# Two mixer blocks with gated convolutional feed-forward layers over 1024 tokens

A Trainium2 kernel in Tile, and a series of changes to it. Each change is traced through the code, then its result is given.

The kernel handles 1024 tokens as two halves of 512, with features on the partitions. `unit` and `split` cut weights and activations into a high and a low float32r part, and `gemm` sums three products of them in PSUM tiles of tag `pm`; vector and scalar instructions evacuate these into tiles of a few tags with fixed slot counts. The mixers (`sgu`, `lru` and `rwkv` in block one, `s5` and `ret` in block two) are Python generators that exchange data with the projections through DRAM tiles such as `pd`, `yd` and `zd`. `weave` advances a mixer or `s5_prep` between the steps of a projection or `ffn`, and so fixes the code order in which the two are traced. The framework adds the semaphores from the recorded tile accesses, and a tile's slot is passed on once its last access is done.

## The inputs

The reference program's inputs, by name, type and shape:

~~~text
x: float32 [1, 1024, 1024]
c: float32 [1, 1024]
w_mod: float32 [1, 1024, 6144]
b_mod: float32 [1, 6144]
norm_mix: float32 [1, 1024]
w_in: float32 [1, 1024, 2688]
w_out: float32 [1, 1024, 1024]
sgu_ln_g: float32 [1, 256]
sgu_ln_b: float32 [1, 256]
sgu_w: float32 [1, 4, 128, 128]
sgu_b: float32 [1, 4, 128]
lru_conv_w: float32 [1, 4, 384]
lru_conv_b: float32 [1, 384]
lru_w_a: float32 [1, 6, 64, 64]
lru_b_a: float32 [1, 384]
lru_w_x: float32 [1, 6, 64, 64]
lru_b_x: float32 [1, 384]
lru_lambda: float32 [1, 384]
rwkv_mu: float32 [1, 1408]
rwkv_w0: float32 [1, 384]
rwkv_w2: float32 [1, 64, 384]
rwkv_a0: float32 [1, 384]
rwkv_a2: float32 [1, 64, 384]
rwkv_g2: float32 [1, 128, 384]
rwkv_k_k: float32 [1, 384]
rwkv_k_a: float32 [1, 384]
rwkv_r_k: float32 [1, 6, 64]
rwkv_ln_w: float32 [1, 384]
rwkv_ln_b: float32 [1, 384]
norm_ffn: float32 [1, 1024]
ffn_w_up: float32 [1, 1024, 5632]
ffn_conv_w: float32 [1, 3, 2816]
ffn_conv_b: float32 [1, 2816]
ffn_w_down: float32 [1, 2816, 1024]
norm_final: float32 [1024]
w_in_2: float32 [1, 1024, 2048]
s5_lambda_re_2: float32 [1, 32, 64]
s5_lambda_im_2: float32 [1, 32, 64]
s5_b_re_2: float32 [1, 32, 64, 16]
s5_b_im_2: float32 [1, 32, 64, 16]
s5_c_re_2: float32 [1, 32, 16, 64]
s5_c_im_2: float32 [1, 32, 16, 64]
s5_d_2: float32 [1, 512]
s5_log_step_2: float32 [1, 32]
s5_glu_w_2: float32 [1, 512, 512]
s5_glu_b_2: float32 [1, 512]
s5_out_gain_2: float32 [1, 512]
ret_gn_gain_2: float32 [1, 512]
w_out_2: float32 [1, 1024, 1024]
ln1_g_2: float32 [1, 1024]
ln1_b_2: float32 [1, 1024]
ffn_w_up_2: float32 [1, 1024, 5632]
ffn_conv_w_2: float32 [1, 3, 2816]
ffn_conv_b_2: float32 [1, 2816]
ffn_w_down_2: float32 [1, 2816, 1024]
ln2_g_2: float32 [1, 1024]
ln2_b_2: float32 [1, 1024]
~~~

## The kernel

This version passes the check below. Parts that the changes do not touch are left out, as marked.

~~~python
import math
from contextlib import ExitStack
import numpy as np
import concourse.bass as bass
from concourse import mybir
F32 = mybir.dt.float32
F32R = mybir.dt.float32r
AF = mybir.ActivationFunctionType
ALU = mybir.AluOpType
PSUM = bass.MemoryType.PSUM
DRAM = bass.MemoryType.DRAM
P = 128
D = 1024
S = 1024
T = 512
KT = 8
FF = 22
GROUPS = [4, 4, 4, 4, 4, 2]
EPS = 1e-6
LN_EPS = 1e-5
GN_EPS = 64e-5
DECAY = -math.exp(-0.5)
ALPHA = 2.0 ** 0.25
_PAR = [
# ... lines 25 to 29 left out
    ("s5_d_2", 4), ("s5_glu_b_2", 4), ("s5_out_gain_2", 4), ("ret_gn_gain_2", 4),
    ("ln1_g_2", 8), ("ln1_b_2", 8), ("ffn_conv_w_2", 66), ("ffn_conv_b_2", 22),
    ("ln2_g_2", 8), ("ln2_b_2", 8),
]
PAR = {}
# ... lines 35 to 38 left out
NPAR = _o
def _constants():
# ... lines 41 to 44 left out
    def put(name, a):
        off[name] = (sum(c.shape[1] for c in cols), a.shape[1])
        cols.append(np.ascontiguousarray(a.astype(f)))
    put("ident", np.eye(P))
    head = (i[:, None] // 64) == (i[None, :] // 64)
    put("ones", np.ones((P, P)))
    put("hones", head * 1.0)
    put("center", np.eye(P) - head / 64.0)
# ... lines 53 to 66 left out
    put("causal", (i[:, None] <= i[None, :]) * 1.0)
    sm = np.ones((P, 64))
    sm[:, 0] = 0.0
    put("scanm", sm)
# ... lines 71 to 83 left out
def _rope():
    f = np.float32
    fr = np.power(f(10000.0), -np.arange(32, dtype=f) / f(32)).astype(f)
    a = (np.arange(S, dtype=f)[None, :] * np.tile(fr, 4)[:, None]).astype(f)
    return np.stack([np.cos(a), np.sin(a)]).astype(f)
RETC = _retention()
ROPE = _rope()
CONST, COFF = _constants()
def _fm(v):
    return np.ascontiguousarray(np.asarray(v).reshape(-1, P).T)
def _wtiles(w, order):
    k = w.shape[0] // P
    t = w.reshape(k, P, w.shape[1] // P, P).transpose(2, 1, 0, 3)
    return np.ascontiguousarray(t[order]).reshape(len(order), P, k * P)
# ... lines 98 to 106 left out
WIN_C = [19, 20, 13, 14, 15, 10, 16, 11, 17, 12, 18]
WIN_U = [0, 1]
WIN_B = [4, 5, 6, 7, 8, 9]
def layout(inp):
    g = {k: np.asarray(v) for k, v in inp.items()}
    A = {}
# ... lines 113 to 121 left out
    A["w_mod"] = np.ascontiguousarray(g["w_mod"][0])
    w = g["w_in"][0]
    A["w_in"] = _wtiles(w, WIN_C + WIN_U + WIN_B)
    A["w_inv"] = np.ascontiguousarray(
        w[:, 256:512].reshape(2, 4, P, 256).transpose(0, 2, 1, 3)).reshape(2, P, 1024)
# ... lines 127 to 166 left out
class K:
    def __init__(self, tc, A, ctx, dbg=None):
        self.tc, self.nc, self.A, self.ctx = tc, tc.nc, A, ctx
        self.dbgs = dbg or {}
        pool = lambda name, bufs=1, **k: ctx.enter_context(tc.tile_pool(name=name, bufs=bufs, **k))
        self.cst = pool("cst")
        self.xp = pool("xp", 10)
        self.ap = pool("ap", 32)
        self.wp = pool("wp", 3)
        self.gp = pool("gp", 5)
        self.mp = pool("mp", 8)
        self.dp = pool("dp", space=DRAM)
# ... lines 179 to 181 left out
        self.par_t = self.cst.tile([P, NPAR], F32, name="par")
        self.con_t = self.cst.tile([P, CONST.shape[1]], F32, name="con")
# ... lines 184 to 186 left out
    def par(self, name, j=0, n=1):
        o, k = PAR[name]
        return self.par_t[:, o + j:o + j + n]
    def con(self, name):
        o, k = COFF[name]
        return self.con_t[:, o:o + k]
    def small(self, n, name):
        return self.cst.tile([P, n], F32, name=name, tag=name)
    def m2(self, name="m2", w=512, dt=F32):
        return self.mp.tile([P, 520], dt, name=name, tag="m2")[:, 0:w]
    def m4(self, name="m4"):
        return self.mp.tile([P, 1024], F32, name=name, tag="m4", bufs=6)
    def mt(self, w, name, bufs=2):
        return self.mp.tile([P, w], F32, name=name, tag=name, bufs=bufs)
    def x4(self, n, w=512):
        return self.mp.tile([P, 520], F32, name=f"x4{n}", tag=f"x4{n}", bufs=1)[:, 0:w]
    def ps(self, name="px"):
        return self.px.tile([P, 512], F32, name=name, tag="px")
    def pmm(self, name="pm"):
        return self.pm.tile([P, 512], F32, name=name, tag="pm")
    def dram(self, shape, name):
        return self.dp.tile(shape, F32, name=name, tag=name)
    def dbg(self, name, ap):
        if name in self.dbgs:
            self.nc.sync.dma_start(self.dbgs[name], ap)
    def unit(self, src):
        nc = self.nc
        raw = self.wp.tile([P, 1024], F32, name="wr", tag="wr", bufs=2)
        nc.sync.dma_start(raw, src)
        h = self.wp.tile([P, 1024], F32R, name="wh", tag="wh")
        l = self.wp.tile([P, 1024], F32R, name="wl", tag="wl")
        nc.scalar.copy(h, raw)
        nc.vector.tensor_sub(l, raw, h.bitcast(F32))
        return h, l
    def split(self, src):
        nc = self.nc
        h = self.ap.tile([P, T], F32R, name="ah", tag="a")
        l = self.ap.tile([P, T], F32R, name="al", tag="a")
        nc.scalar.copy(h, src)
        nc.vector.tensor_sub(l, src, h.bitcast(F32))
        return h, l
    def mm3(self, ps, w, x, start, stop):
        mm = self.nc.tensor.matmul
        mm(ps, w[1], x[0], start=start, stop=False)
        mm(ps, w[0], x[1], start=False, stop=False)
        mm(ps, w[0], x[0], start=False, stop=stop)
    def gemm(self, u, xs, ps=None):
        ps = self.pmm() if ps is None else ps
        n = len(xs)
        for k, x in enumerate(xs):
            sl = slice(k * P, k * P + P)
            self.mm3(ps, (u[0][:, sl], u[1][:, sl]), x, k == 0, k == n - 1)
        return ps
    def rstd(self, sq, eps, n=1024.0):
        nc = self.nc
        ps = self.ps("st")
        for b in range(4):
            nc.tensor.matmul(ps[:, b:b + 1], sq[:, b * P:b * P + P], self.con("ones")[:, 0:1], start=True, stop=True)
        r = self.mt(4, "rs")
        nc.vector.tensor_scalar(r, ps[:, 0:4], 1.0 / n, eps, op0=ALU.mult, op1=ALU.add)
        nc.scalar.sqrt(r, r)
        nc.vector.reciprocal(r, r)
        dg = self.gp.tile([P, T], F32, name="dg", tag="cv")
        for b in range(4):
            nc.vector.tensor_scalar(dg[:, b * P:b * P + P], self.con("ident"), r[:, b:b + 1], None, op0=ALU.mult)
        pb = self.ps("rb")
        nc.tensor.matmul(pb, self.con("ones"), dg, start=True, stop=True)
        rb = self.gp.tile([P, T], F32, name="rb", tag="rb", bufs=1)
        nc.scalar.copy(rb, pb)
        return rb
    def sumsq(self, tiles):
        nc = self.nc
        acc = self.gp.tile([P, T], F32, name="sq", tag="sq", bufs=1)
        for k, x in enumerate(tiles):
            if k == 0:
                nc.scalar.square(acc, x)
            else:
                t = self.gp.tile([P, T], F32, name="sqt", tag="cv")
                nc.scalar.square(t, x)
                nc.vector.tensor_add(acc, acc, t)
        return acc
    def norm_mod(self, tiles, G, SH):
        nc = self.nc
        rb = self.rstd(self.sumsq(tiles), EPS)
        out = []
        for k, x in enumerate(tiles):
            t = self.gp.tile([P, T], F32, name="nt", tag="cv")
            nc.vector.scalar_tensor_tensor(t, x, G[:, k:k + 1], rb, op0=ALU.mult, op1=ALU.mult)
            h = self.ap.tile([P, T], F32R, name="ah", tag="a")
            l = self.ap.tile([P, T], F32R, name="al", tag="a")
            nc.scalar.activation(h, t, AF.Identity, bias=SH[:, k:k + 1])
            nc.vector.scalar_tensor_tensor(l, t, SH[:, k:k + 1], h.bitcast(F32), op0=ALU.add, op1=ALU.subtract)
            out.append((h, l))
        return out
    def mod_init(self):
        nc = self.nc
        self.cact = self.small(8, "cact")
        nc.scalar.activation(self.cact, self.par("c", 0, 8), AF.Silu)
        self.mod = self.small(48, "mod")
    def mod_chunk(self, m, eng):
        nc = self.nc
        acc = self.m4("macc")
        for k in range(KT):
            raw = self.wp.tile([P, 1024], F32, name="wm", tag="wr", bufs=2)
            nc.sync.dma_start(raw, self.A["w_mod"][k * P:k * P + P, m * 1024:(m + 1) * 1024])
            c = self.cact[:, k:k + 1]
            if k == 0:
                nc.vector.tensor_scalar(acc, raw, c, None, op0=ALU.mult)
            else:
                nc.vector.scalar_tensor_tensor(acc, raw, c, acc, op0=ALU.mult, op1=ALU.add)
            yield
        ps = self.ps("mod")
        for f in range(8):
            nc.tensor.matmul(ps[:, f:f + 1], acc[:, f * P:f * P + P], self.con("ones")[:, 0:1], start=True, stop=True)
        nc.vector.tensor_add(self.mod[:, m * 8:m * 8 + 8], ps[:, 0:8], self.par("b_mod", m * 8, 8))
        yield
    def gain(self, norm, sc, name):
        g = self.small(8, name)
        self.nc.vector.scalar_tensor_tensor(g, self.mod[:, sc * 8:sc * 8 + 8], 1.0, self.par(norm, 0, 8), op0=ALU.add, op1=ALU.mult)
        return g
    def consts1(self):
        nc, A = self.nc, self.A
        ld = lambda name, w: (lambda t: (nc.sync.dma_start(t, A[name]), t)[1])(self.cst.tile([P, w], F32, name=name, tag=name))
        self.sguw = ld("sgu_w", 512)
        self.sgub = ld("sgu_b", 256)
        self.gates = ld("gates", 768)
        self.lora = ld("lora", 768)
        w4 = self.sguw.rearrange("p (h t) -> p h t", h=4)
        nc.vector.tensor_mul(w4, w4, self.con("causal").unsqueeze(1).to_broadcast((P, 4, P)))
        for q in range(2):
            ps = self.ps("rsw")
            for h in range(2):
                nc.tensor.matmul(ps[64 * h:64 * h + 64, 0:P], self.con("ones")[:, 0:64], w4[:, 2 * q + h, :], start=True, stop=True)
            nc.vector.scalar_tensor_tensor(self.sgub[:, q * P:q * P + P], ps[:, 0:P], self.par("sgu_ln_b", q),
                                           self.sgub[:, q * P:q * P + P], op0=ALU.mult, op1=ALU.add)
        self.mu1 = self.small(11, "mu1")
        nc.vector.tensor_scalar(self.mu1, self.par("rwkv_mu", 0, 11), -1.0, 1.0, op0=ALU.mult, op1=ALU.add)
        self.ka1 = self.small(3, "ka1")
        nc.vector.tensor_scalar(self.ka1, self.par("rwkv_k_a", 0, 3), -1.0, 1.0, op0=ALU.mult, op1=ALU.add)
        lam = self.par("lru_lambda", 0, 3)
        a = self.small(3, "spa")
        nc.scalar.activation(a, lam, AF.Abs)
        nc.scalar.activation(a, a, AF.Exp, scale=-1.0)
        nc.scalar.activation(a, a, AF.Ln, bias=1.0)
        b = self.small(3, "spb")
        nc.vector.tensor_scalar(b, lam, -1.0, 0.0, op0=ALU.mult, op1=ALU.max)
        self.sp8 = self.small(3, "sp8")
        nc.vector.tensor_add(a, a, b)
        nc.vector.tensor_scalar(self.sp8, a, 8.0, None, op0=ALU.mult)
        self.sp8n = self.small(3, "sp8n")
        nc.vector.tensor_scalar(self.sp8n, a, -8.0, None, op0=ALU.mult)
        self.tail_c = self.small(11, "tail_c")
        self.tail_x = self.small(9, "tail_x")
        self.h_lru = self.small(3, "h_lru")
        self.state = [self.small(64, f"st{j}") for j in range(3)]
        for j in range(3):
            nc.vector.memset(self.state[j], 0.0)
        self.ttf = [self.small(512, f"ttf{n}") for n in range(2)]
        for n in range(2):
            nc.gpsimd.memset(self.ttf[n], 0.0)
        self.tails = {}
    def conv(self, ps, taps, bias, tail, half, out):
# ... lines 349 to 351 left out
        for d in range(1, n):
            nc.vector.scalar_tensor_tensor(out[:, d:], ps[:, :T - d], taps[d], out[:, d:], op0=ALU.mult, op1=ALU.add)
            if half:
                nc.vector.scalar_tensor_tensor(out[:, 0:d], tail[:, n - 1 - d:n - 1], taps[d], out[:, 0:d], op0=ALU.mult, op1=ALU.add)
        if not half:
            nc.scalar.copy(tail, ps[:, T - n + 1:T])
    def w_in(self, half, hs):
        nc, A = self.nc, self.A
        pd = self.dram([22, P, T], f"p{half}")
        self.pd = getattr(self, "pd", {})
        self.pd[half] = pd
        for i, tl in enumerate(WIN_C):
            ps = self.gemm(self.unit(A["w_in"][i]), hs)
            o = self.gp.tile([P, T], F32, name="pc", tag="cv")
            j = tl - 10
            nc.scalar.activation(o, ps, AF.Copy, scale=self.mu1[:, j:j + 1])
            mu = self.par("rwkv_mu", j)
            nc.vector.scalar_tensor_tensor(o[:, 1:], ps[:, :T - 1], mu, o[:, 1:], op0=ALU.mult, op1=ALU.add)
            if half:
                nc.vector.scalar_tensor_tensor(o[:, 0:1], self.tail_c[:, j:j + 1], mu, o[:, 0:1], op0=ALU.mult, op1=ALU.add)
            else:
                nc.scalar.copy(self.tail_c[:, j:j + 1], ps[:, T - 1:T])
            nc.sync.dma_start(pd[j], o)
            yield
        uv = [self.unit(A["w_inv"][n]) for n in range(2)]
        for b2 in range(2):
            ps = self.pmm()
            for b in range(2):
                sl = slice((2 * b2 + b) * P, (2 * b2 + b + 1) * P)
                for k in range(KT):
                    u, kk = uv[k // 4], k % 4
                    x = (hs[k][0][:, sl], hs[k][1][:, sl])
                    w = (u[0][:, kk * 256:kk * 256 + 256], u[1][:, kk * 256:kk * 256 + 256])
                    o = ps[:, b * 256:b * 256 + 256]
                    nc.tensor.matmul(o, x[1], w[0], start=k == 0, stop=False)
                    nc.tensor.matmul(o, x[0], w[1], start=False, stop=False)
                    nc.tensor.matmul(o, x[0], w[0], start=False, stop=k == KT - 1)
            v = self.gp.tile([P, T], F32, name="pv", tag="cv")
            nc.scalar.activation(v, ps, AF.Gelu_apprx_tanh)
            nc.sync.dma_start(pd[13 + b2], v)
            yield
        for n in range(2):
            ps = self.gemm(self.unit(A["w_in"][11 + n]), hs)
            u = self.gp.tile([P, T], F32, name="pu", tag="cv")
            nc.scalar.activation(u, ps, AF.Gelu_apprx_tanh)
            nc.sync.dma_start(pd[11 + n], u)
            yield
        for n in range(6):
            ps = self.gemm(self.unit(A["w_in"][13 + n]), hs)
            o = self.gp.tile([P, T], F32, name="pb", tag="cv")
            if n < 3:
                taps = [self.par("lru_conv_w", 3 * (3 - d) + n) for d in range(4)]
                self.conv(ps, taps, self.par("lru_conv_b", n), self.tail_x[:, 3 * n:3 * n + 3], half, o)
            else:
                nc.scalar.activation(o, ps, AF.Gelu_apprx_tanh)
            nc.sync.dma_start(pd[15 + n], o)
            yield
    def take(self, half, j, name="pt"):
        t = self.m2(name)
        self.nc.sync.dma_start(t, self.pd[half][j])
        return t
    def sgu(self, half, put):
        nc = self.nc
        w4 = self.sguw.rearrange("p (h t) -> p h t", h=4)
        vs = []
        for b2 in range(2):
            v = self.take(half, 13 + b2, "sv")
            vv = v.rearrange("p (b d) -> p b d", b=2)
            for b in range(2):
                st = self.mt(6, "bst")
                mv = self.mt(2, "bmv")
                nc.vector.bn_stats(st, vv[:, b])
                nc.vector.bn_aggr(mv, st)
                rr = self.mt(1, "brs")
                nc.vector.tensor_scalar(rr, mv[:, 1:2], LN_EPS, None, op0=ALU.add)
                nc.scalar.sqrt(rr, rr)
                nc.vector.reciprocal(rr, rr)
                nc.vector.tensor_scalar(vv[:, b], vv[:, b], mv[:, 0:1], rr, op0=ALU.subtract, op1=ALU.mult)
            vs.append(vv)
            yield
        for q in range(2):
            u = self.take(half, 11 + q, "su")
            ps = self.ps("sg")
            for n in range(4):
                for h in range(2):
                    hd = 2 * q + h
                    nc.tensor.matmul(ps[64 * h:64 * h + 64, n * P:n * P + P], vs[n // 2][:, n % 2, hd * 64:hd * 64 + 64],
                                     w4[:, hd, :], start=True, stop=True)
            t = self.m2("st")
            t3, p3 = (a.rearrange("p (n t) -> p n t", n=4) for a in (t, ps))
            nc.vector.scalar_tensor_tensor(t3, p3, self.par("sgu_ln_g", q),
                                           self.sgub[:, q * P:q * P + P].unsqueeze(1).to_broadcast((P, 4, P)),
                                           op0=ALU.mult, op1=ALU.add)
            nc.vector.tensor_mul(t, t, u)
            put(q, t)
            yield
    def lru(self, half, put):
        nc = self.nc
        for j in range(3):
            xr = self.take(half, 15 + j, "xr")
            g = []
            for n, bn in enumerate(("lru_b_a", "lru_b_x")):
                ps = self.ps("lg")
                nc.tensor.matmul(ps, self.gates[:, (3 * n + j) * P:(3 * n + j + 1) * P], xr, start=True, stop=True)
                t = self.m2("lgt")
                nc.scalar.activation(t, ps, AF.Sigmoid, bias=self.par(bn, j))
                g.append(t)
            r, i = g
            nc.vector.tensor_mul(i, i, xr)
            a = xr
            nc.scalar.activation(a, r, AF.Exp, scale=self.sp8n[:, j:j + 1])
            nc.scalar.activation(r, r, AF.Tanh, scale=self.sp8[:, j:j + 1])
            a2 = self.m2("a2")
            nc.scalar.square(a2, a)
            nc.vector.scalar_tensor_tensor(r, a2, 1.0, r, op0=ALU.add, op1=ALU.mult)
            nc.scalar.sqrt(r, r)
            nc.vector.tensor_mul(i, i, r)
            h = a2
            nc.vector.tensor_tensor_scan(h, a, i, self.h_lru[:, j:j + 1] if half else 0.0, op0=ALU.mult, op1=ALU.add)
            if not half:
                nc.vector.tensor_copy(self.h_lru[:, j:j + 1], h[:, T - 1:T])
            yg = self.take(half, 18 + j, "yg")
            nc.vector.tensor_mul(h, h, yg)
            put(2 + j, h)
            yield
    def rwkv(self, half, put):
        nc = self.nc
        mm = nc.tensor.matmul
        CH = 8
# ... lines 481 to 488 left out
        for j in range(3):
# ... lines 490 to 524 left out
            AR, BK = self.m4("AR"), self.m4("BK")
# ... lines 526 to 530 left out
            E = cm.rearrange("p (c e t) -> p c e t", c=4, e=2)
# ... lines 532 to 550 left out
            BT, UV, RX = self.m4("BT"), self.m4("UV"), self.m4("RX")
# ... lines 552 to 573 left out
            M = []
# ... lines 575 to 603 left out
            TT = self.m2("TT")
            TTv = TT.rearrange("p (u s t) -> p u s t", u=8, s=2)
            id32 = self.con("id32")
            i8 = id32.unsqueeze(1).to_broadcast((P, 8, 32))
            ps = self.ps("n0")
# ... lines 609 to 613 left out
            X = self.mt(256, "X", 2)
            Xv = X.rearrange("p (u t) -> p u t", u=8)
            b8 = lambda n: self.con(n).unsqueeze(1).to_broadcast((P, 8, 32))
            nc.vector.tensor_mul(Xv, pn, b8("lm0"))
            nc.vector.tensor_sub(TTv[:, :, 0], i8, Xv)
            for q in range(4):
                qs = slice(32 * q, 32 * q + 32)
                s, b = (0, q) if q < 2 else (1, q - 2)
                o = (64 if s == 0 else 0) + 32 * b
                for h in range(2):
                    nc.gpsimd.tensor_mul(TTv[qs, 4 * h:4 * h + 4, 1], M[h][qs, :, s, o:o + 32],
                                         self.con("lm0T")[qs].unsqueeze(1).to_broadcast((32, 4, 32)))
            nc.vector.tensor_sub(TTv[:, :, 1], i8, TTv[:, :, 1])
            yield
            for lv in range(1, 5):
# ... lines 629 to 634 left out
                X = self.mt(256, "X", 2)
# ... lines 636 to 648 left out
            F = self.ttf[j % 2]
# ... lines 650 to 656 left out
            for u, (h, c) in enumerate(blocks):
                for s in range(2):
                    q = 2 * s
                    o = 32 if s else 96
                    mm(pn[32 * q + 32:32 * q + 64, 0, u], M[h][32 * q:32 * q + 32, c, s, o:o + 32], TTv[32 * q:32 * q + 32, u, 0],
                       start=True, stop=True, tile_position=(32 * q, 32 * q + 32))
            X = self.mt(256, "X", 2)
# ... lines 664 to 675 left out
            W = self.m2("W")
# ... lines 677 to 689 left out
            MR = self.m4("MR")
            MR5 = MR.rearrange("p (c s n k) -> p c s n k", c=4, s=2, n=2)
            for s in range(2):
# ... lines 693 to 695 left out
                for c in range(4):
                    for h in range(2):
                        hs_ = slice(64 * h, 64 * h + 64)
                        mm(p4[hs_, c, 0], W3[rs, 4 * h + c], BT4[rs, c, s, 64 * h:64 * h + 64], start=True, stop=True)
                        mm(p4[hs_, c, 1], W3[rs, 4 * h + c], M[h][rs, c, s, 64 * s:64 * s + 64], start=True, stop=True)
                nc.vector.tensor_sub(MR5[:, :, s, 0], self.con("id64").unsqueeze(1).to_broadcast((P, 4, 64)), p4[:, :, 0])
                nc.vector.tensor_sub(MR5[:, :, s, 1], A4[:, :, 3 * s], p4[:, :, 1])
            yield
            SC = self.m2("SC")
            S3 = SC.rearrange("p (c v) -> p c v", c=CH)
            nc.vector.tensor_scalar(S3[:, 0], self.state[j], ef[:, CH:CH + 1], None, op0=ALU.mult)
            for ch in range(CH):
                c, s = ch // 2, 1 - ch % 2
                ps = self.ps("sc")
                for h in range(2):
# ... lines 711 to 713 left out
                    mm(ps[hs_, 0:64], MR5[hs_, c, s, 0], S3[hs_, ch], start=False, stop=True)
                dst = S3[:, ch + 1] if ch < CH - 1 else self.state[j]
                nc.vector.tensor_scalar(dst, ps[:, 0:64], ef[:, ch:ch + 1], None, op0=ALU.mult)
            yield
# ... lines 718 to 729 left out
            pv = self.ps("gn")
            mm(pv, self.con("hones"), t, start=True, stop=True)
            nc.vector.tensor_scalar(t, pv, 1.0 / 64, GN_EPS, op0=ALU.mult, op1=ALU.add)
            nc.scalar.sqrt(t, t)
            nc.vector.reciprocal(t, t)
            nc.vector.tensor_mul(y, y, t)
            nc.scalar.activation(y, y, AF.Identity, scale=self.par("rwkv_ln_w", j), bias=self.par("rwkv_ln_b", j))
            nc.vector.tensor_add(y, y, bv)
            pg = self.ps("g2")
            mm(pg, self.lora[:, 384 + j * P:384 + j * P + P], xg, start=True, stop=True)
            nc.vector.tensor_mul(y, y, pg)
            put(5 + j, y)
            yield
    def scan_mask(self):
        if not hasattr(self, "scm"):
            self.scm = self.small(512, "scm")
            self.nc.gpsimd.tensor_copy(self.scm.rearrange("p (c t) -> p c t", c=8),
                                       self.con("scanm").unsqueeze(1).to_broadcast((P, 8, 64)))
        return self.scm
    def mix1(self, half):
        yd = self.dram([8, P, T], f"y{half}")
        self.yd = getattr(self, "yd", {})
        self.yd[half] = yd
        def put(k, t):
            self.nc.sync.dma_start(yd[k], t)
        yield from self.sgu(half, put)
        yield from self.lru(half, put)
        yield from self.rwkv(half, put)
    def acts(self, src):
        out = []
        for k in range(KT):
            t = self.gp.tile([P, T], F32, name="ya", tag="cv")
            self.nc.sync.dma_start(t, src[k])
            out.append(self.split(t))
        return out
    def w_out1(self, half, ys, xs):
        nc = self.nc
        for f in range(8):
            ps = self.gemm(self.unit(self.A["w_out"][f]), ys)
            x = self.xp.tile([P, T], F32, name="x", tag="x")
            nc.sync.dma_start(x, self.A["xT"][f, :, half * T:half * T + T])
            nc.vector.scalar_tensor_tensor(x, ps, self.mod[:, 16 + f:17 + f], x, op0=ALU.mult, op1=ALU.add)
            xs.append(x)
            yield
    def ffn(self, blk, half, hs, acc):
        nc, A = self.nc, self.A
        sfx = "" if blk == 1 else "_2"
        up, down = A[f"up{blk}"], A[f"down{blk}"]
        tails = self.tails.setdefault(blk, self.small(44, f"ft{blk}"))
        first = 0
        un = 0
        pend = None
        def down_group(grp):
            nonlocal un
            n0, gs, gt = grp
            per = 8 // gs
            for uu in range(gs):
                u = self.unit(down[un])
                un += 1
                for q in range(per):
                    f = uu * per + q
                    ps = self.pmm()
                    for k in range(gs):
                        o = k * per * P + q * P
                        self.mm3(ps, (u[0][:, o:o + P], u[1][:, o:o + P]), gt[k], k == 0, k == gs - 1)
                    if blk == 1:
                        nc.vector.scalar_tensor_tensor(acc[f], ps, self.mod[:, 40 + f:41 + f], acc[f], op0=ALU.mult, op1=ALU.add)
                    elif n0 == 0:
                        nc.vector.scalar_tensor_tensor(acc[f], acc[f], ALPHA, ps, op0=ALU.mult, op1=ALU.add)
                    else:
                        nc.vector.tensor_add(acc[f], acc[f], ps)
                yield
        for gs in GROUPS:
            cvs = []
            for i in range(gs):
                n = first + i
                ps = self.gemm(self.unit(up[n]), hs)
                cv = self.gp.tile([P, T], F32, name="cv", tag="cv")
                taps = [self.par("ffn_conv_w" + sfx, 22 * (2 - d) + n) for d in range(3)]
                self.conv(ps, taps, self.par("ffn_conv_b" + sfx, n), tails[:, 2 * n:2 * n + 2], half, cv)
                nc.scalar.activation(cv, cv, AF.Silu)
                cvs.append(cv)
                yield
            gt = []
            for i in range(gs):
                n = first + i
                ps = self.gemm(self.unit(up[22 + n]), hs)
                nc.vector.tensor_mul(cvs[i], cvs[i], ps)
                gt.append(self.split(cvs[i]))
                yield
            if pend is not None:
                yield from down_group(pend)
            pend = (first, gs, gt)
            first += gs
        yield from down_group(pend)
    def s5_prep(self):
        nc, A = self.nc, self.A
        mul, add, sub = nc.vector.tensor_mul, nc.vector.tensor_add, nc.vector.tensor_sub
        NG = 32
        self.Ed, self.Gd, self.Fd = (self.dram([4, P, 1024], n) for n in ("s5E", "s5G", "s5F"))
        self.tab = self.dram([4, 3, P, 520], "s5t")
        sgn = self.con("sign")
        q = {}
        def sm(name):
            q[name] = self.cst.tile([P, NG], F32, name="s5" + name, tag="s5" + name)
            return q[name]
# ... lines 836 to 876 left out
        yield
        pw = self.m4("s5pw")
        PR, PI = (pw[:, 288 * n:288 * n + 288].rearrange("p (g k) -> p g k", k=9) for n in range(2))
        rv = self.m2("s5rv")
        QR, QI = (rv[:, 256 * n:256 * n + 256].rearrange("p (g k) -> p g k", k=8) for n in range(2))
# ... lines 882 to 893 left out
        yield
        bb = self.m4("s5bb")
        nc.sync.dma_start(bb, A["s5b"])
        gc = lambda t: t.rearrange("p (g c) -> p g c", g=NG)
        B1, B2 = gc(bb[:, 0:512]), gc(bb[:, 512:1024])
        Wb = self.m4("s5wb")
        W1, W2 = gc(Wb[:, 0:512]), gc(Wb[:, 512:1024])
        tm = self.m2("s5tm")
# ... lines 902 to 915 left out
        s5d = self.cst.tile([P, 8], F32, name="s5d", tag="s5d")
# ... lines 917 to 926 left out
        for b in range(4):
            gs = slice(8 * b, 8 * b + 8)
            E = self.m4("s5E")
# ... lines 930 to 946 left out
            for k0 in (1, 0):
                F = self.m4("s5F")
# ... lines 949 to 977 left out
        for b in range(4):
# ... lines 979 to 1002 left out
            yield
    def consts2(self):
        nc = self.nc
        self.s5x = self.small(32, "s5x")
        nc.gpsimd.memset(self.s5x, 0.0)
        self.retR = self.small(256, "retR")
        nc.gpsimd.memset(self.retR, 0.0)
    def w_in2(self, half, hs):
        nc, A = self.nc, self.A
        pd = self.dram([12, P, T], f"q{half}")
        ud = self.dram([2, P, 1024], f"u{half}")
        self.qd = getattr(self, "qd", {})
        self.ud = getattr(self, "ud", {})
        self.qd[half], self.ud[half] = pd, ud
        def tokens(cols):
            pss = [self.pmm() for _ in range(4)]
            for un in range(4):
                u = self.unit(A["w_in2t"][un])
                for b in range(4):
                    for kk in range(2):
                        k = 2 * un + kk
                        x = [cols(t, b) for t in hs[k]]
                        w = [t[:, kk * 512:kk * 512 + 512] for t in u]
                        nc.tensor.matmul(pss[b], x[1], w[0], start=k == 0, stop=False)
                        nc.tensor.matmul(pss[b], x[0], w[1], start=False, stop=False)
                        nc.tensor.matmul(pss[b], x[0], w[0], start=False, stop=k == KT - 1)
                yield pss
        uts = [self.m4("ut") for _ in range(2)]
        for f in range(4):
            ps = self.gemm(self.unit(A["w_in2"][8 + f]), hs)
            o = self.gp.tile([P, T], F32, name="pu", tag="cv")
            for b in range(2):
                nc.scalar.copy(o[:, b * 256:b * 256 + 256].rearrange("p (l h n) -> p l h n", l=2, h=4),
                               ps[:, b * 256:b * 256 + 256].rearrange("p (n h l) -> p l h n", n=32, h=4))
            pt = self.ps("ut")
            for i in range(4):
                nc.tensor.transpose(pt[:, i * P:i * P + P], o[:, i * P:i * P + P], self.con("ident"))
            for b in range(2):
                nc.scalar.copy(uts[b].rearrange("p (g l c) -> p l g c", g=32, l=2)[:, :, 8 * f:8 * f + 8],
                               pt[:, b * 256:b * 256 + 256].rearrange("p (l g c) -> p l g c", l=2, g=8))
            yield
        for b in range(2):
            u8 = self.m4("u8")
            nc.vector.transpose(u8, uts[b])
            nc.sync.dma_start(ud[b], u8)
        yield
        for n in range(4):
            ps = self.gemm(self.unit(A["w_in2"][n]), hs)
            o = self.gp.tile([P, T], F32, name="pq", tag="cv")
            nc.scalar.copy(o, ps)
            nc.sync.dma_start(pd[n], o)
            yield
        for pss in tokens(lambda t, i: t[:, i * P:i * P + P]):
            yield
        for b in range(4):
            o = self.gp.tile([P, T], F32, name="pv", tag="cv")
            nc.scalar.copy(o, pss[b])
            nc.sync.dma_start(pd[4 + b], o)
        for n in range(4):
            ps = self.gemm(self.unit(A["w_in2"][4 + n]), hs)
            o = self.gp.tile([P, T], F32, name="pg", tag="cv")
            nc.scalar.activation(o, ps, AF.Silu)
            nc.sync.dma_start(pd[8 + n], o)
            yield
    def s5(self, half, put):
# ... lines 1068 to 1070 left out
        for b in range(4):
            E, G, F = self.m4("E"), self.m4("G"), self.m4("F")
# ... lines 1073 to 1108 left out
            for g in range(8):
                o = ps[:, g * 64:g * 64 + 64]
                nc.tensor.matmul(o.rearrange("p (b n) -> p b n", b=2), G[:, g * P:g * P + P], uv[:, g], start=True, stop=False)
                nc.tensor.matmul(o, F[:, g * P:g * P + P], x3[:, g, 0:64], start=False, stop=True)
            y8 = self.m2("y8")
            nc.scalar.activation(y8, ps, AF.Gelu_apprx_tanh)
# ... lines 1115 to 1119 left out
            for i in range(4):
                nc.tensor.transpose(ps[:, i * P:i * P + P], yt[:, i * P:i * P + P], self.con("ident"))
            yf = self.x4(b)
            for i in range(2):
# ... lines 1124 to 1134 left out
        for f2 in range(2):
            u = self.unit(self.A["glu"][f2])
            for f in range(2):
# ... lines 1138 to 1142 left out
                z = self.gp.tile([P, T], F32, name="glz", tag="cv")
                nc.scalar.activation(z, ps, AF.Sigmoid, bias=self.par("s5_glu_b_2", n))
                mul(ys[n], ys[n], z)
            yield
        rb = self.rstd(self.sumsq(ys), LN_EPS, 512.0)
        for n in range(4):
            nc.vector.scalar_tensor_tensor(ys[n], ys[n], self.par("s5_out_gain_2", n), rb, op0=ALU.mult, op1=ALU.mult)
            put(n, ys[n])
        yield
    def ret(self, half, put):
        nc = self.nc
        mul, add, sub = nc.vector.tensor_mul, nc.vector.tensor_add, nc.vector.tensor_sub
        mm = nc.tensor.matmul
        pd = self.qd[half]
        ld = lambda src, name: (lambda t: (nc.sync.dma_start(t, src), t)[1])(self.m2(name))
        cos, sin = (ld(self.A["rope"][n, :, half * T:half * T + T], f"rope{n}") for n in range(2))
        rc = self.m4("retc")[:, 0:769]
        nc.sync.dma_start(rc, self.A["ret"])
        mask = rc[:, 0:512].rearrange("p (h t) -> p h t", h=4)
# ... lines 1162 to 1165 left out
        for n in range(2):
            a1, a2 = ld(pd[2 * n], "r1"), ld(pd[2 * n + 1], "r2")
            t = self.m4("rt")
            mul(t[:, 0:512], a2, sin)
            mul(t[:, 512:1024], a1, sin)
# ... lines 1171 to 1176 left out
        q, k = qk
        qx = self.m4("qx")
        for n in range(2):
            mul(v4(qx[:, n * 512:n * 512 + 512]), v4(q[n]), b4(xi))
        kt = self.m4("kt")
        for n in range(2):
            ps = self.ps("rk")
            for b in range(4):
                nc.tensor.transpose(ps[:, b * P:b * P + P], k[n][:, b * P:b * P + P], self.con("ident"))
            mul(v4(kt[:, n * 512:n * 512 + 512]), v4(ps), b4(zeta))
        yield
        vs = []
        for c2 in range(2):
            v = self.m4("rv")
            nc.sync.dma_start(v.rearrange("p (b x) -> p b x", b=2), pd[4 + 2 * c2:6 + 2 * c2].rearrange("b p x -> p b x"))
            v3 = v.rearrange("p (h e) -> p h e", h=8)
# ... lines 1193 to 1196 left out
        RS = self.m4("RS").rearrange("p (b n e) -> p b n e", b=4, n=2)
        carry = self.retR.rearrange("p (n e) -> p n e", n=2)
        nc.gpsimd.tensor_copy(RS[:, 0], carry)
        for b in range(4):
            ps = self.ps("rr")[:, 0:256].rearrange("p (n e) -> p n e", n=2)
            for h in range(4):
                hs = slice(32 * h, 32 * h + 32)
                for n in range(2):
                    mm(ps[hs, n], kt[:, n * 512 + b * P + 32 * h:n * 512 + b * P + 32 * h + 32], vs[b][:, h * P:h * P + P], start=True, stop=True)
            dst = RS[:, b + 1] if b < 3 else carry
            nc.vector.scalar_tensor_tensor(dst, RS[:, b], g128, ps, op0=ALU.mult, op1=ALU.add)
        yield
        for h in range(4):
# ... lines 1210 to 1225 left out
            pv = self.ps("rv")
            mm(pv, self.con("ones"), t, start=True, stop=True)
            nc.vector.tensor_scalar(t, pv, 1.0 / P, LN_EPS, op0=ALU.mult, op1=ALU.add)
            nc.scalar.sqrt(t, t)
# ... lines 1230 to 1234 left out
            yield
    def mix2(self, half):
        yd = self.dram([8, P, T], f"z{half}")
        self.zd = getattr(self, "zd", {})
        self.zd[half] = yd
        def put(k, t):
            self.nc.sync.dma_start(yd[k], t)
        yield from self.s5(half, put)
        yield from self.ret(half, put)
    def norm_final(self, half, xs):
        nc = self.nc
        xd = self.dram([8, P, T], f"xn{half}")
        self.xn = getattr(self, "xn", {})
        self.xn[half] = xd
        rb = self.rstd(self.sumsq(xs), EPS)
        out = []
        for k, x in enumerate(xs):
            t = self.gp.tile([P, T], F32, name="nt", tag="cv")
            nc.vector.scalar_tensor_tensor(t, x, self.par("norm_final", k), rb, op0=ALU.mult, op1=ALU.mult)
            nc.sync.dma_start(xd[k], t)
            out.append(self.split(t))
        return out
    def w_out2(self, half, ys, xs):
        nc = self.nc
        for f in range(8):
            ps = self.gemm(self.unit(self.A["w_out2"][f]), ys)
            x = self.xp.tile([P, T], F32, name="x", tag="x")
            nc.sync.dma_start(x, self.xn[half][f])
            nc.vector.scalar_tensor_tensor(x, x, ALPHA, ps, op0=ALU.mult, op1=ALU.add)
            xs.append(x)
            yield
    def layer_norm(self, xs, g, b):
        nc = self.nc
        acc = self.gp.tile([P, T], F32, name="sm", tag="sq", bufs=1)
        nc.vector.tensor_add(acc, xs[0], xs[1])
        for x in xs[2:]:
            nc.vector.tensor_add(acc, acc, x)
        ps = self.ps("mu")
        nc.tensor.matmul(ps, self.con("ones"), acc, start=True, stop=True)
        for x in xs:
            nc.vector.scalar_tensor_tensor(x, ps, -1.0 / 1024, x, op0=ALU.mult, op1=ALU.add)
        rb = self.rstd(self.sumsq(xs), LN_EPS)
        for k, x in enumerate(xs):
            nc.vector.scalar_tensor_tensor(x, x, self.par(g, k), rb, op0=ALU.mult, op1=ALU.mult)
            nc.scalar.activation(x, x, AF.Identity, bias=self.par(b, k))
def weave(main, fill, ratio):
    acc = 0.0
    for _ in main:
        acc += ratio
        while fill is not None and acc >= 1.0:
            acc -= 1.0
            if next(fill, "end") == "end":
                fill = None
    if fill is not None:
        for _ in fill:
            pass
def run(g):
    for _ in g:
        pass
def body(tc, A, out, dbg=None, upto=99):
    with ExitStack() as ctx:
        k = K(tc, A, ctx, dbg)
        nc = tc.nc
        k.mod_init()
        k.consts1()
        k.consts2()
        xload = lambda half: [(lambda t: (nc.sync.dma_start(t, A["xT"][f, :, half * T:half * T + T]), t)[1])(
            k.xp.tile([P, T], F32, name="x0", tag="x")) for f in range(8)]
        for m in (1, 0):
            run(k.mod_chunk(m, None))
        G1 = k.gain("norm_mix", 1, "G1")
        h = k.norm_mod(xload(0), G1, k.mod[:, 0:8])
        prep = k.s5_prep()
        weave(k.w_in(0, h), prep, 1.0)
        h = k.norm_mod(xload(1), G1, k.mod[:, 0:8])
        weave(k.w_in(1, h), k.mix1(0), 1.5)
        for m in (2, 4, 3, 5):
            run(k.mod_chunk(m, None))
        k.dbg("mod", k.mod)
        xa, xb = [], []
        run(k.w_out1(0, k.acts(k.yd[0]), xa))
        G2 = k.gain("norm_ffn", 4, "G2")
        h = k.norm_mod(xa, G2, k.mod[:, 24:32])
        weave(k.ffn(1, 0, h, xa), k.mix1(1), 0.6)
        run(k.w_out1(1, k.acts(k.yd[1]), xb))
        for n in range(8):
            k.dbg(f"x2_{n}", xa[n])
        h2a = k.norm_final(0, xa)
        h = k.norm_mod(xb, G2, k.mod[:, 24:32])
        run(k.w_in2(0, h2a))
        weave(k.ffn(1, 1, h, xb), k.mix2(0), 0.3)
        ya = []
        run(k.w_out2(0, k.acts(k.zd[0]), ya))
        for n in range(8):
            k.dbg(f"z0_{n}", k.zd[0][n])
        h2b = k.norm_final(1, xb)
        k.layer_norm(ya, "ln1_g_2", "ln1_b_2")
        for n in range(8):
            k.dbg(f"x3_{n}", ya[n])
        run(k.w_in2(1, h2b))
        h = [k.split(x) for x in ya]
        weave(k.ffn(2, 0, h, ya), k.mix2(1), 0.3)
        yb = []
        run(k.w_out2(1, k.acts(k.zd[1]), yb))
        k.layer_norm(ya, "ln2_g_2", "ln2_b_2")
        for n in range(8):
            nc.sync.dma_start(out[n * P:n * P + P, 0:T], ya[n])
        k.layer_norm(yb, "ln1_g_2", "ln1_b_2")
        h = [k.split(x) for x in yb]
        run(k.ffn(2, 1, h, yb))
        k.layer_norm(yb, "ln2_g_2", "ln2_b_2")
        for n in range(8):
            nc.sync.dma_start(out[n * P:n * P + P, T:2 * T], yb[n])
def kernel(**inputs):
    import concourse.bacc as _bacc
    import concourse.tile as _tile
    from concourse import mybir as _mybir
    from concourse.bass_utils import run_bass_kernel_spmd as _run
    nc = _bacc.Bacc("TRN2", target_bir_lowering=False, num_devices=1)
    arrays, A = {}, {}
    for name, a in layout(inputs).items():
        arrays[f"in_{name}_dram"] = a
        A[name] = nc.dram_tensor(f"in_{name}_dram", a.shape, _mybir.dt.from_np(a.dtype), kind="ExternalInput").ap()
    out = nc.dram_tensor("out_0_dram", (D, S), _mybir.dt.float32, kind="ExternalOutput").ap()
    with _tile.TileContext(nc) as tc:
        body(tc, A, out)
    r = _run(nc, [arrays], core_ids=[0])
    return np.ascontiguousarray(r.results[0]["out_0_dram"].T)[None]
~~~

## The check

Each version is built for the chip and then run in the instruction-level simulator with its race detector on. The run must end, and the outputs must be finite and agree with the reference within bounds. A version can fail by a data race (a PSUM bank conflict among them), a semaphore race, a deadlock, NaN or inf, wrong values, a read of memory that it has not written, or a refusal by the build. The simulator fills memory that was never written with NaN and refuses most reads of bytes that still belong to an earlier tile. Tile gives a tile its slot at its first write; tiles of one tag take their slots in the order in which the code first writes them, while other ready work may be reordered; a deadlock over slots is found when the kernel is built.

## Change 1, to the kernel above

This one passes the check and is taken as given; a later change starts from it.

~~~diff
--- before.py
+++ after.py
@@ -265,9 +265,9 @@
                 nc.scalar.square(t, x)
                 nc.vector.tensor_add(acc, acc, t)
         return acc
-    def norm_mod(self, tiles, G, SH):
-        nc = self.nc
-        rb = self.rstd(self.sumsq(tiles), EPS)
+    def norm_mod(self, tiles, G, SH, rb=None):
+        nc = self.nc
+        rb = self.rstd(self.sumsq(tiles), EPS) if rb is None else rb
         out = []
         for k, x in enumerate(tiles):
             t = self.gp.tile([P, T], F32, name="nt", tag="cv")
~~~

## Change 2, on top of change 1

This one passes the check and is taken as given; some later changes start from it.

~~~diff
--- before.py
+++ after.py
@@ -1,5 +1,6 @@
 import math
 from contextlib import ExitStack
+from itertools import chain
 import numpy as np
 import concourse.bass as bass
 from concourse import mybir
@@ -285,19 +286,22 @@
         self.mod = self.small(48, "mod")
     def mod_chunk(self, m, eng):
         nc = self.nc
-        acc = self.m4("macc")
+        acc = [self.gp.tile([P, T], F32, name="macc", tag="cv") for _ in range(2)]
         for k in range(KT):
             raw = self.wp.tile([P, 1024], F32, name="wm", tag="wr", bufs=2)
             nc.sync.dma_start(raw, self.A["w_mod"][k * P:k * P + P, m * 1024:(m + 1) * 1024])
             c = self.cact[:, k:k + 1]
-            if k == 0:
-                nc.vector.tensor_scalar(acc, raw, c, None, op0=ALU.mult)
-            else:
-                nc.vector.scalar_tensor_tensor(acc, raw, c, acc, op0=ALU.mult, op1=ALU.add)
-            yield
-        ps = self.ps("mod")
+            for n in range(2):
+                r = raw[:, n * T:n * T + T]
+                if k == 0:
+                    nc.vector.tensor_scalar(acc[n], r, c, None, op0=ALU.mult)
+                else:
+                    nc.vector.scalar_tensor_tensor(acc[n], r, c, acc[n], op0=ALU.mult, op1=ALU.add)
+            yield
+        ps = self.pmm("mod")
         for f in range(8):
-            nc.tensor.matmul(ps[:, f:f + 1], acc[:, f * P:f * P + P], self.con("ones")[:, 0:1], start=True, stop=True)
+            o = (f % 4) * P
+            nc.tensor.matmul(ps[:, f:f + 1], acc[f // 4][:, o:o + P], self.con("ones")[:, 0:1], start=True, stop=True)
         nc.vector.tensor_add(self.mod[:, m * 8:m * 8 + 8], ps[:, 0:8], self.par("b_mod", m * 8, 8))
         yield
     def gain(self, norm, sc, name):
@@ -752,9 +756,9 @@
         self.yd[half] = yd
         def put(k, t):
             self.nc.sync.dma_start(yd[k], t)
+        yield from self.rwkv(half, put)
         yield from self.sgu(half, put)
         yield from self.lru(half, put)
-        yield from self.rwkv(half, put)
     def acts(self, src):
         out = []
         for k in range(KT):
@@ -1258,7 +1262,11 @@
         nc = self.nc
         for f in range(8):
             ps = self.gemm(self.unit(self.A["w_out2"][f]), ys)
-            x = self.xp.tile([P, T], F32, name="x", tag="x")
+            if half:
+                two = self.m4("x2") if f % 2 == 0 else two
+                x = two[:, (f % 2) * T:(f % 2) * T + T]
+            else:
+                x = self.xp.tile([P, T], F32, name="x", tag="x")
             nc.sync.dma_start(x, self.xn[half][f])
             nc.vector.scalar_tensor_tensor(x, x, ALPHA, ps, op0=ALU.mult, op1=ALU.add)
             xs.append(x)
@@ -1277,17 +1285,17 @@
         for k, x in enumerate(xs):
             nc.vector.scalar_tensor_tensor(x, x, self.par(g, k), rb, op0=ALU.mult, op1=ALU.mult)
             nc.scalar.activation(x, x, AF.Identity, bias=self.par(b, k))
-def weave(main, fill, ratio):
+def weave(main, fill, ratio, steps=None):
     acc = 0.0
-    for _ in main:
+    n = 0
+    while steps is None or n < steps:
+        if next(main, "end") == "end":
+            return
+        n += 1
         acc += ratio
-        while fill is not None and acc >= 1.0:
+        while acc >= 1.0:
             acc -= 1.0
-            if next(fill, "end") == "end":
-                fill = None
-    if fill is not None:
-        for _ in fill:
-            pass
+            next(fill, "end")
 def run(g):
     for _ in g:
         pass
@@ -1295,34 +1303,43 @@
     with ExitStack() as ctx:
         k = K(tc, A, ctx, dbg)
         nc = tc.nc
-        k.mod_init()
-        k.consts1()
-        k.consts2()
         xload = lambda half: [(lambda t: (nc.sync.dma_start(t, A["xT"][f, :, half * T:half * T + T]), t)[1])(
             k.xp.tile([P, T], F32, name="x0", tag="x")) for f in range(8)]
+        x0 = xload(0)
+        k.mod_init()
+        rb = k.rstd(k.sumsq(x0), EPS)
         for m in (1, 0):
             run(k.mod_chunk(m, None))
         G1 = k.gain("norm_mix", 1, "G1")
-        h = k.norm_mod(xload(0), G1, k.mod[:, 0:8])
-        prep = k.s5_prep()
-        weave(k.w_in(0, h), prep, 1.0)
-        h = k.norm_mod(xload(1), G1, k.mod[:, 0:8])
-        weave(k.w_in(1, h), k.mix1(0), 1.5)
-        for m in (2, 4, 3, 5):
-            run(k.mod_chunk(m, None))
+        h0 = k.norm_mod(x0, G1, k.mod[:, 0:8], rb)
+        k.consts1()
+        k.consts2()
+        wa = k.w_in(0, h0)
+        mods = chain(*(k.mod_chunk(m, None) for m in (2, 4, 3, 5)))
+        weave(wa, mods, 1.0, 11)
+        h1 = k.norm_mod(xload(1), G1, k.mod[:, 0:8])
+        fill = k.mix1(0)
+        main = chain(wa, k.w_in(1, h1))
+        for _ in range(32):
+            weave(main, fill, R1, 1)
+            next(mods, None)
+        run(fill)
+        run(mods)
         k.dbg("mod", k.mod)
         xa, xb = [], []
         run(k.w_out1(0, k.acts(k.yd[0]), xa))
         G2 = k.gain("norm_ffn", 4, "G2")
         h = k.norm_mod(xa, G2, k.mod[:, 24:32])
-        weave(k.ffn(1, 0, h, xa), k.mix1(1), 0.6)
-        run(k.w_out1(1, k.acts(k.yd[1]), xb))
+        fill = chain(k.mix1(1), k.s5_prep())
+        weave(k.ffn(1, 0, h, xa), fill, 0.9)
+        weave(k.w_out1(1, k.acts(k.yd[1]), xb), fill, 0.9)
         for n in range(8):
             k.dbg(f"x2_{n}", xa[n])
         h2a = k.norm_final(0, xa)
         h = k.norm_mod(xb, G2, k.mod[:, 24:32])
         run(k.w_in2(0, h2a))
-        weave(k.ffn(1, 1, h, xb), k.mix2(0), 0.3)
+        run(fill)
+        weave(k.ffn(1, 1, h, xb), k.mix2(0), 0.32)
         ya = []
         run(k.w_out2(0, k.acts(k.zd[0]), ya))
         for n in range(8):
@@ -1333,18 +1350,23 @@
             k.dbg(f"x3_{n}", ya[n])
         run(k.w_in2(1, h2b))
         h = [k.split(x) for x in ya]
-        weave(k.ffn(2, 0, h, ya), k.mix2(1), 0.3)
+        main = k.ffn(2, 0, h, ya)
+        weave(main, k.mix2(1), 0.36, 66 - 6)
         yb = []
         run(k.w_out2(1, k.acts(k.zd[1]), yb))
+        k.layer_norm(yb, "ln1_g_2", "ln1_b_2")
+        run(main)
+        h = [k.split(x) for x in yb]
+        main = k.ffn(2, 1, h, yb)
+        weave(main, iter(()), 0, 8)
         k.layer_norm(ya, "ln2_g_2", "ln2_b_2")
         for n in range(8):
             nc.sync.dma_start(out[n * P:n * P + P, 0:T], ya[n])
-        k.layer_norm(yb, "ln1_g_2", "ln1_b_2")
-        h = [k.split(x) for x in yb]
-        run(k.ffn(2, 1, h, yb))
+        run(main)
         k.layer_norm(yb, "ln2_g_2", "ln2_b_2")
         for n in range(8):
             nc.sync.dma_start(out[n * P:n * P + P, T:2 * T], yb[n])
+R1 = 1.6
 def kernel(**inputs):
     import concourse.bacc as _bacc
     import concourse.tile as _tile
~~~

## Change 3, on top of change 2

~~~diff
--- before.py
+++ after.py
@@ -756,9 +756,9 @@
         self.yd[half] = yd
         def put(k, t):
             self.nc.sync.dma_start(yd[k], t)
-        yield from self.rwkv(half, put)
         yield from self.sgu(half, put)
         yield from self.lru(half, put)
+        yield from self.rwkv(half, put)
     def acts(self, src):
         out = []
         for k in range(KT):
@@ -1262,11 +1262,7 @@
         nc = self.nc
         for f in range(8):
             ps = self.gemm(self.unit(self.A["w_out2"][f]), ys)
-            if half:
-                two = self.m4("x2") if f % 2 == 0 else two
-                x = two[:, (f % 2) * T:(f % 2) * T + T]
-            else:
-                x = self.xp.tile([P, T], F32, name="x", tag="x")
+            x = self.xp.tile([P, T], F32, name="x", tag="x")
             nc.sync.dma_start(x, self.xn[half][f])
             nc.vector.scalar_tensor_tensor(x, x, ALPHA, ps, op0=ALU.mult, op1=ALU.add)
             xs.append(x)
~~~

The change puts `rwkv` last in `mix1` again and makes `w_out2` take its `x` tiles from `xp` for both halves. Two things are to be checked: whether the ten slots of tag `x` serve the `yb` tiles while `ya` still awaits the rest of `main`, and whether `mix1(1)` in the new order makes every `put` into `yd[1]` before `acts` reads it.

Pool `xp` has 10 slots. The eight `ya` tiles are the `acc` of `ffn(2, 0)`, which `weave(main, k.mix2(1), 0.36, 66 - 6)` stops after 60 of its 66 steps. Six `down_group` steps remain, which together add into every `acc[f]`, and `ya` is last read by the DMA to `out`. Two slots are free: `w_out2(1)` fills them for f = 0 and 1, and the `x` of f = 2 waits for a `ya` tile.

No `ya` tile is freed before `k.layer_norm(ya, "ln2_g_2", "ln2_b_2")`. Its `sm` tile has tag `sq`, one slot, and comes in code order after the `sm` of `k.layer_norm(yb, "ln1_g_2", "ln1_b_2")`, which must first add `yb[2]` to `yb[7]`. `yb[2]` is the waiting tile, so the circle closes at `nc.sync.dma_start(x, self.xn[half][f])`.

In `mix1`, each of the three generators makes its last `put` before its last yield, and their yields sum to the same count in either order. The 59 advances (66 × 0.9) that fill `yd[1]` in the passing version it starts from also fill it here. `mix1(0)` is not as safe: each `weave(main, fill, R1, 1)` starts `acc` at 0.0 and grants one advance, so the fifth advance, `lru` at j = 0, loads `pd[18]` when `w_in(0)` has written only up to `pd[15]`. The deadlock stops the build before that read of unwritten data can show.

Verdict: it deadlocks.

Result: the version deadlocked.

~~~text
DeadlockException: Deadlock detected!
Tile x_18843 (needed by I-18844, InstDMACopy from kernel.py::1266) is waiting for a slot of tag 'x' (without tag= or offset=, a tile's tag is its name) of pool 'xp' (bufs=10); all of that tag's slots are held by x_14879, x_14913, x_14947, x_14981, x_15015, x_15049, x_15083, x_15117, x_18775, x_18809.
Tile pm_18954 (needed by I-18955, InstMatmult from kernel.py::231) is waiting for a slot of tag 'pm' (without tag= or offset=, a tile's tag is its name) of pool 'pm' (bufs=4); all of that tag's slots are held by pm_18818, pm_18852, pm_18886, pm_18920.
Tile wh_19127 (needed by I-19129, InstTensorCopy from kernel.py::219) is waiting for a slot of tag 'wh' (without tag= or offset=, a tile's tag is its name) of pool 'wp' (bufs=3); all of that tag's slots are held by wh_18950, wh_18984, wh_19093.
[cut]
~~~

## Change 4, to the kernel above

~~~diff
--- before.py
+++ after.py
@@ -285,19 +285,22 @@
         self.mod = self.small(48, "mod")
     def mod_chunk(self, m, eng):
         nc = self.nc
-        acc = self.m4("macc")
+        acc = [self.gp.tile([P, T], F32, name="macc", tag="cv") for _ in range(2)]
         for k in range(KT):
             raw = self.wp.tile([P, 1024], F32, name="wm", tag="wr", bufs=2)
             nc.sync.dma_start(raw, self.A["w_mod"][k * P:k * P + P, m * 1024:(m + 1) * 1024])
             c = self.cact[:, k:k + 1]
-            if k == 0:
-                nc.vector.tensor_scalar(acc, raw, c, None, op0=ALU.mult)
-            else:
-                nc.vector.scalar_tensor_tensor(acc, raw, c, acc, op0=ALU.mult, op1=ALU.add)
-            yield
-        ps = self.ps("mod")
+            for n in range(2):
+                r = raw[:, n * T:n * T + T]
+                if k == 0:
+                    nc.vector.tensor_scalar(acc[n], r, c, None, op0=ALU.mult)
+                else:
+                    nc.vector.scalar_tensor_tensor(acc[n], r, c, acc[n], op0=ALU.mult, op1=ALU.add)
+            yield
+        ps = self.pmm("mod")
         for f in range(8):
-            nc.tensor.matmul(ps[:, f:f + 1], acc[:, f * P:f * P + P], self.con("ones")[:, 0:1], start=True, stop=True)
+            o = (f % 4) * P
+            nc.tensor.matmul(ps[:, f:f + 1], acc[f // 4][:, o:o + P], self.con("ones")[:, 0:1], start=True, stop=True)
         nc.vector.tensor_add(self.mod[:, m * 8:m * 8 + 8], ps[:, 0:8], self.par("b_mod", m * 8, 8))
         yield
     def gain(self, norm, sc, name):
~~~

The change splits the `macc` accumulator of `mod_chunk` into two `cv` tiles and takes its PSUM tile from `pmm` instead of `ps`. Two things are to be checked: whether the two `macc` tiles, held over eight steps, leave the five slots of `cv` enough room for the neighbouring users, and whether `acc[f // 4][:, o:o + P]` names the same columns of `w_mod` for every `f`.

`mod_chunk` runs only through `run(...)`, so nothing else is traced between its steps. Chunks 1 and 0 follow `consts1` and `consts2`, which take no `cv` tile; chunks 2, 4, 3, 5 follow the weave of `w_in(1)`, whose `cv` tiles each end in a DMA to `pd`. The two `macc` tiles take slots at k = 0 and are last read by the eight matmuls. With the two of the preceding chunk that makes 4 of 5 slots, and those earlier tiles wait for nothing later. The `pm` tile is read by the `tensor_add` into `self.mod` with no gemm open around it, so there is room.

With T = 512, `acc[n]` sums columns n * 512 to n * 512 + 511 of `raw`: k = 0 writes each half, k = 1 to 7 add. For each f the slice begins at (f // 4) * 512 + (f % 4) * 128 = f * 128, the old column. The eight matmuls write separate columns of one bank with `start=True`; the Trainium skill's page "PSUM — Partial Sum Buffer" states that this clears status bits and not data, and no column accumulates afterwards. `ps[:, 0:8]` holds the same eight sums.

Verdict: it passes the check.

Result: the version passed the check.

## Change 5, on top of change 2

~~~diff
--- before.py
+++ after.py
@@ -1351,7 +1351,7 @@
         run(k.w_in2(1, h2b))
         h = [k.split(x) for x in ya]
         main = k.ffn(2, 0, h, ya)
-        weave(main, k.mix2(1), 0.36, 66 - 6)
+        weave(main, k.mix2(1), 0.36, 66 - 10)
         yb = []
         run(k.w_out2(1, k.acts(k.zd[1]), yb))
         k.layer_norm(yb, "ln1_g_2", "ln1_b_2")
~~~

The change pauses `ffn(2, 0)` ten steps before its end instead of six, ahead of `w_out2` for the second half. Two things are to be checked: whether the 32 slots of tag `a` hold the sixteen tiles from `acts` beside the `h` and `gt` tiles that `main` still needs, and whether `mix2(1)` makes its last `put` into `zd[1]` within 56 steps at ratio 0.36.

`GROUPS = [4, 4, 4, 4, 4, 2]` gives `ffn` 8 steps for the first group, 12 for each of the next four, 8 for the last and 2 for the closing `down_group`: 66. After 56 steps the last group's four gemms have still to read `h`, and the fifth group's `down_group` is pending. Tag `a` therefore holds 16 tiles of `h` and 8 of `gt`, leaving 8 of 32 slots. `k.acts(k.zd[1])` needs 16: four pairs fit, and the `ah` of the fifth waits.

Only the matmuls of `main` can free a slot, and `run(main)` stands after `w_out2(1)`. Each `w_out2` gemm reads all eight pairs, so the units of f = 0, 1 and 2 keep the three slots of `wh` and the unit of f = 3 waits. The units of `main` come later in the order of that tag, so they get no slot, `h` and `gt` stay held, and the circle is closed.

At ratio 0.36, 56 steps grant `mix2(1)` 20 advances. A missing `put` would appear only as unwritten data during a run; the build stops earlier, at the copy into `ah` in `split`.

Verdict: it deadlocks.

Result: the version deadlocked.

~~~text
DeadlockException: Deadlock detected!
Tile ah_18576 (needed by I-18578, InstTensorCopy from kernel.py::226) is waiting for a slot of tag 'a' of pool 'ap' (bufs=32); all of that tag's slots are held by ah_15875, ah_15879, ah_15883, ah_15887, ah_15891, ah_15895, ah_15899, ah_15903, ah_18230, ah_18266, ah_18338, ah_18374, ah_18552, ah_18558, ah_18564, ah_18570, al_15876, al_15880, al_15884, al_15888, al_15892, al_15896, al_15900, al_15904, al_18231, al_18267, al_18339, al_18375, al_18553, al_18559, al_18565, al_18571.
Tile wh_18701 (needed by I-18703, InstTensorCopy from kernel.py::219) is waiting for a slot of tag 'wh' (without tag= or offset=, a tile's tag is its name) of pool 'wp' (bufs=3); all of that tag's slots are held by wh_18600, wh_18634, wh_18667.
[cut]
~~~

## Change 6, to the kernel above

~~~diff
--- before.py
+++ after.py
@@ -1,5 +1,6 @@
 import math
 from contextlib import ExitStack
+from itertools import chain
 import numpy as np
 import concourse.bass as bass
 from concourse import mybir
@@ -752,9 +753,9 @@
         self.yd[half] = yd
         def put(k, t):
             self.nc.sync.dma_start(yd[k], t)
+        yield from self.rwkv(half, put)
         yield from self.sgu(half, put)
         yield from self.lru(half, put)
-        yield from self.rwkv(half, put)
     def acts(self, src):
         out = []
         for k in range(KT):
@@ -1258,7 +1259,11 @@
         nc = self.nc
         for f in range(8):
             ps = self.gemm(self.unit(self.A["w_out2"][f]), ys)
-            x = self.xp.tile([P, T], F32, name="x", tag="x")
+            if half:
+                two = self.m4("x2") if f % 2 == 0 else two
+                x = two[:, (f % 2) * T:(f % 2) * T + T]
+            else:
+                x = self.xp.tile([P, T], F32, name="x", tag="x")
             nc.sync.dma_start(x, self.xn[half][f])
             nc.vector.scalar_tensor_tensor(x, x, ALPHA, ps, op0=ALU.mult, op1=ALU.add)
             xs.append(x)
@@ -1315,8 +1320,9 @@
         run(k.w_out1(0, k.acts(k.yd[0]), xa))
         G2 = k.gain("norm_ffn", 4, "G2")
         h = k.norm_mod(xa, G2, k.mod[:, 24:32])
-        weave(k.ffn(1, 0, h, xa), k.mix1(1), 0.6)
-        run(k.w_out1(1, k.acts(k.yd[1]), xb))
+        fill = chain(k.mix1(1), k.s5_prep())
+        weave(k.ffn(1, 0, h, xa), fill, 0.9)
+        weave(k.w_out1(1, k.acts(k.yd[1]), xb), fill, 0.9)
         for n in range(8):
             k.dbg(f"x2_{n}", xa[n])
         h2a = k.norm_final(0, xa)
~~~

The change runs `rwkv` first in `mix1`, places second-half `w_out2` results in `m4` tiles, and weaves `mix1(1)` plus another `s5_prep` into `ffn(1, 0)` and `w_out1`. Two things are to be checked: whether the second `s5_prep` can take the single-slot tiles of the first and leave correct tables, and whether four `x2` tiles can keep `m4` slots until the final output.

`weave` still ends with `for _ in fill`, so the first `s5_prep` is traced completely inside `weave(k.w_in(0, h), prep, 1.0)`. The second takes the one-slot `cst` tags of `sm` again. The first set has no later user: `q` is a local dict, `s5` is called only from `mix2`, and `mix2(0)` starts with `ffn(1, 1)`. So every old `cst` slot comes free, and `self.Ed`, `self.Gd`, `self.Fd` and `self.tab` are bound to the new tiles. The weave over `ffn(1, 0)` drains the whole chain, `mix1(1)` with its eight puts first, before `k.acts(k.yd[1])` is evaluated. The weave over `w_out1` then meets an exhausted `fill`, sets it to None and runs its eight steps.

Tag `m4` has 6 slots, and eight results in halves of 512 columns need four `x2` tiles. `mix2(1)` is drained before `w_out2(1)`, so its `m4` tiles have no later access. `layer_norm`, `split` and `ffn(2, 1)` draw on `gp`, `wp`, `ap`, `pm`, `px` and the tag `rs`, never on `m4`. The four tiles stay until the last output DMAs.

Verdict: it passes the check.

Result: the version passed the check.

## Change 7, on top of change 6

~~~diff
--- before.py
+++ after.py
@@ -1,6 +1,5 @@
 import math
 from contextlib import ExitStack
-from itertools import chain
 import numpy as np
 import concourse.bass as bass
 from concourse import mybir
@@ -1320,9 +1319,8 @@
         run(k.w_out1(0, k.acts(k.yd[0]), xa))
         G2 = k.gain("norm_ffn", 4, "G2")
         h = k.norm_mod(xa, G2, k.mod[:, 24:32])
-        fill = chain(k.mix1(1), k.s5_prep())
-        weave(k.ffn(1, 0, h, xa), fill, 0.9)
-        weave(k.w_out1(1, k.acts(k.yd[1]), xb), fill, 0.9)
+        weave(k.ffn(1, 0, h, xa), k.mix1(1), 0.6)
+        run(k.w_out1(1, k.acts(k.yd[1]), xb))
         for n in range(8):
             k.dbg(f"x2_{n}", xa[n])
         h2a = k.norm_final(0, xa)
~~~

The change drops the `chain` import, weaves `mix1(1)` alone into `ffn(1, 0)` at ratio 0.6, and runs `w_out1` for the second half unwoven. Two things are to be checked: whether the `s5_prep` woven into `w_in(0)` supplies every table that `s5` reads, and whether `weave` finishes `mix1(1)` before `acts` reads `yd[1]`.

`w_in` yields 11 + 2 + 2 + 6 = 21 times, so `weave(k.w_in(0, h), prep, 1.0)` advances `prep` at most 21 times, and its closing `for _ in fill` traces whatever is left. `s5_prep` now runs once and in full. Its DRAM tiles have the tags `s5E`, `s5G`, `s5F` and `s5t` in pool `dp`, and no other `self.dram` call uses these names. The only line that used `chain` is removed together with the import, so no name is left undefined.

`ffn(1, 0)` has 66 steps, which at ratio 0.6 grant `mix1(1)` 39 advances; the drain traces any rest inside the same call. By its return `rwkv` has put slices 5 to 7, `sgu` 0 and 1, and `lru` 2 to 4, all eight of `yd[1]`. `k.acts(k.yd[1])` is an argument of the next statement, so its eight loads come later in the code, and the framework orders each load behind the write of the DRAM tile it reads. `run` then takes `w_out1` through its eight steps and fills `xb`.

Verdict: it passes the check.

Result: the version passed the check.
